# Intended later issue point for the layer-0 constant loads, and the gain-folding arithmetic split into its own step placed after the latent projections

A Trainium2 kernel in Tile, reviewed for correctness before it was run.

## The reference

~~~python
import math
import jax, jax.numpy as jnp
from jax import lax
import numpy as np
D_MODEL = 1024
BATCH = 1
SEQ = 256
DEPTH = 2
CTX_LEN = 256
GRID_W = 64
MLA_HEADS = 8
MLA_NOPE = 64
MLA_ROPE = 32
MLA_V = 64
MLA_QK = MLA_NOPE + MLA_ROPE
Q_LORA = 768
KV_LORA = 256
NA_HEADS = 8
NA_DIM = 64
NA_KH = 8
NA_KW = 16
D_FF = 4 * D_MODEL
N_BRANCH = 2
ROPE_BASE = 10000.0
ROPE_PAIRS = MLA_ROPE // 4
EPS = 1e-6
Q_BLOCK = 128
OFF_CQ = N_BRANCH * D_MODEL
OFF_CKV = OFF_CQ + Q_LORA
OFF_KR = OFF_CKV + KV_LORA
OFF_NA = OFF_KR + MLA_ROPE
IN_COLS = OFF_NA + 3 * NA_HEADS * NA_DIM
kernel_name = "hybrid_mla_natten_dit_trunk"
def rms_norm(x, g):
    xf = x.astype(jnp.float32)
    y = xf * lax.rsqrt(jnp.mean(xf * xf, axis=-1, keepdims=True) + EPS)
    return (y * g.astype(jnp.float32)).astype(x.dtype)
def modulate(h, shift, scale):
    return h * (1 + scale) + shift
def rope_half(x, ang):
    m = x.shape[-1] // 2
    x1, x2 = x[..., :m], x[..., m:]
    cos = jnp.cos(ang).astype(x.dtype)
    sin = jnp.sin(ang).astype(x.dtype)
    return jnp.concatenate([x1 * cos - x2 * sin, x1 * sin + x2 * cos], axis=-1)
def rope_2d(x, ang_r, ang_c):
    half = x.shape[-1] // 2
    return jnp.concatenate([rope_half(x[..., :half], ang_r), rope_half(x[..., half:], ang_c)], axis=-1)
def mixer_proj(h, w_in, g_qa, w_uq, g_kva, w_ukv, g_mq, g_mk, g_nq, g_nk):
    b_, s_ = h.shape[0], h.shape[1]
    p = h @ w_in
    gate_logits = p[..., :OFF_CQ]
    c_q = p[..., OFF_CQ:OFF_CKV]
    c_kv = p[..., OFF_CKV:OFF_KR]
    k_r = p[..., OFF_KR:OFF_NA]
    na = p[..., OFF_NA:].reshape(b_, s_, 3, NA_HEADS, NA_DIM)
    mq = (rms_norm(c_q, g_qa) @ w_uq).reshape(b_, s_, MLA_HEADS, MLA_QK)
    kv = (rms_norm(c_kv, g_kva) @ w_ukv).reshape(b_, s_, MLA_HEADS, MLA_NOPE + MLA_V)
    k_nope, mv = kv[..., :MLA_NOPE], kv[..., MLA_NOPE:]
    k_rope = jnp.broadcast_to(k_r[:, :, None, :], (b_, s_, MLA_HEADS, MLA_ROPE))
    mk = jnp.concatenate([k_nope, k_rope], axis=-1)
    mq = rms_norm(mq, g_mq)
    mk = rms_norm(mk, g_mk)
    nq = rms_norm(na[:, :, 0], g_nq)
    nk = rms_norm(na[:, :, 1], g_nk)
    nv = na[:, :, 2]
    return gate_logits, mq, mk, mv, nq, nk, nv
def dense_attention(q, k, v):
    scale = 1.0 / math.sqrt(q.shape[-1])
    s = jnp.einsum("bqhd,bkhd->bhqk", q, k).astype(jnp.float32) * scale
    p = jax.nn.softmax(s, axis=-1).astype(v.dtype)
    return jnp.einsum("bhqk,bkhe->bqhe", p, v)
def blocked_attention(q, k, v):
    b_, s_, h_, d_ = q.shape
    nb = s_ // Q_BLOCK
    qb = jnp.moveaxis(q.reshape(b_, nb, Q_BLOCK, h_, d_), 1, 0)
    ob = lax.map(lambda blk: dense_attention(blk, k, v), qb)
    return jnp.moveaxis(ob, 0, 1).reshape(b_, s_, h_, v.shape[-1])
def neighborhood_attention(q, k, v, k_ctx, v_ctx, rpb):
    b_, s_, h_, d_ = q.shape
    rows = s_ // GRID_W
    kh = min(NA_KH, rows)
    kw = NA_KW
    scale = 1.0 / math.sqrt(d_)
    to_grid = lambda t: t.reshape(b_, rows, GRID_W, h_, d_).transpose(1, 0, 3, 2, 4)
    q_g, k_g, v_g = to_grid(q), to_grid(k), to_grid(v)
    cols = jnp.arange(GRID_W)
    c_start = jnp.clip(cols - kw // 2, 0, GRID_W - kw)
    col_idx = c_start[:, None] + jnp.arange(kw)[None, :]
    dc_idx = col_idx - cols[:, None] + (NA_KW - 1)
    rpb_cols = rpb[:, :, dc_idx]
    def row_fn(args):
        q_r, r = args
        r_start = jnp.clip(r - kh // 2, 0, rows - kh)
        k_rows = lax.dynamic_slice_in_dim(k_g, r_start, kh, axis=0)
        v_rows = lax.dynamic_slice_in_dim(v_g, r_start, kh, axis=0)
        k_win = k_rows[:, :, :, col_idx]
        v_win = v_rows[:, :, :, col_idx]
        dr_idx = r_start + jnp.arange(kh) - r + (NA_KH - 1)
        bias = jnp.transpose(jnp.take(rpb_cols, dr_idx, axis=1), (0, 2, 1, 3))
        s_win = jnp.einsum("bhqd,ibhqjd->bhqij", q_r, k_win).astype(jnp.float32) * scale
        s_win = (s_win + bias.astype(jnp.float32)).reshape(b_, h_, GRID_W, kh * kw)
        s_ctx = jnp.einsum("bhqd,bkhd->bhqk", q_r, k_ctx).astype(jnp.float32) * scale
        p = jax.nn.softmax(jnp.concatenate([s_win, s_ctx], axis=-1), axis=-1).astype(v.dtype)
        p_win = p[..., :kh * kw].reshape(b_, h_, GRID_W, kh, kw)
        p_ctx = p[..., kh * kw:]
        return (jnp.einsum("bhqij,ibhqjd->bhqd", p_win, v_win)
                + jnp.einsum("bhqk,bkhd->bhqd", p_ctx, v_ctx))
    o = lax.map(row_fn, (q_g, jnp.arange(rows)))
    return o.transpose(1, 0, 3, 2, 4).reshape(b_, s_, h_ * d_)
def gated_merge(gate_logits, y_mla, y_na, w_mla_o, w_na_o, w_out):
    g = jax.nn.sigmoid(gate_logits.astype(jnp.float32)).astype(y_mla.dtype)
    y = g[..., :D_MODEL] * (y_mla @ w_mla_o) + g[..., D_MODEL:] * (y_na @ w_na_o)
    return y @ w_out
def squared_relu_mlp(h, w_ff1, w_ff2):
    return jnp.square(jax.nn.relu(h @ w_ff1)) @ w_ff2
def _normal(key, shape, scale):
    return jax.random.normal(key, shape, jnp.float32) * scale
def setup_inputs(seed: int = 0) -> dict:
    key = jax.random.key(seed)
    ks = jax.random.split(key, 24)
    L = DEPTH
    gain = lambda k, n: 1.0 + _normal(k, (L, n), 0.1)
    return {
        "x": _normal(ks[0], (BATCH, SEQ, D_MODEL), 1.0),
        "c": _normal(ks[1], (BATCH, D_MODEL), 1.0),
        "ctx": _normal(ks[2], (BATCH, CTX_LEN, D_MODEL), 1.0),
        "c_ctx": _normal(ks[3], (D_MODEL,), 1.0),
        "w_ada": _normal(ks[4], (L, D_MODEL, 6 * D_MODEL), D_MODEL ** -0.5),
        "b_ada": _normal(ks[5], (L, 6 * D_MODEL), 0.02),
        "g_attn": gain(ks[6], D_MODEL),
        "w_in": _normal(ks[7], (L, D_MODEL, IN_COLS), D_MODEL ** -0.5),
        "g_qa": gain(ks[8], Q_LORA),
        "w_uq": _normal(ks[9], (L, Q_LORA, MLA_HEADS * MLA_QK), Q_LORA ** -0.5),
        "g_kva": gain(ks[10], KV_LORA),
        "w_ukv": _normal(ks[11], (L, KV_LORA, MLA_HEADS * (MLA_NOPE + MLA_V)), KV_LORA ** -0.5),
        "g_mla_q": gain(ks[12], MLA_QK),
        "g_mla_k": gain(ks[13], MLA_QK),
        "g_na_q": gain(ks[14], NA_DIM),
        "g_na_k": gain(ks[15], NA_DIM),
        "rpb": _normal(ks[16], (L, NA_HEADS, 2 * NA_KH - 1, 2 * NA_KW - 1), 0.1),
        "w_mla_o": _normal(ks[17], (L, MLA_HEADS * MLA_V, D_MODEL), (MLA_HEADS * MLA_V) ** -0.5),
        "w_na_o": _normal(ks[18], (L, NA_HEADS * NA_DIM, D_MODEL), (NA_HEADS * NA_DIM) ** -0.5),
        "w_out": _normal(ks[19], (L, D_MODEL, D_MODEL), D_MODEL ** -0.5),
        "g_mlp": gain(ks[20], D_MODEL),
        "w_ff1": _normal(ks[21], (L, D_MODEL, D_FF), D_MODEL ** -0.5),
        "w_ff2": _normal(ks[22], (L, D_FF, D_MODEL), D_FF ** -0.5),
    }
def reference(x, c, ctx, c_ctx, w_ada, b_ada, g_attn, w_in, g_qa, w_uq, g_kva, w_ukv,
              g_mla_q, g_mla_k, g_na_q, g_na_k, rpb, w_mla_o, w_na_o, w_out,
              g_mlp, w_ff1, w_ff2):
    b_, s_, _ = x.shape
    l_ = ctx.shape[1]
    t = jnp.arange(s_)
    inv_freq = ROPE_BASE ** (-jnp.arange(ROPE_PAIRS, dtype=jnp.float32) / ROPE_PAIRS)
    ang_r = ((t // GRID_W).astype(jnp.float32)[:, None] * inv_freq)[:, None, :]
    ang_c = ((t % GRID_W).astype(jnp.float32)[:, None] * inv_freq)[:, None, :]
    silu_c = jax.nn.silu(c)
    silu_ctx = jax.nn.silu(c_ctx)
    x_lat, x_ctx = x, ctx
    for l in range(DEPTH):
        last = l == DEPTH - 1
        mod_lat = (silu_c @ w_ada[l] + b_ada[l])[:, None, :]
        mod_ctx = silu_ctx @ w_ada[l] + b_ada[l]
        sh1, sc1, gt1, sh2, sc2, gt2 = jnp.split(mod_lat, 6, axis=-1)
        csh1, csc1, cgt1, csh2, csc2, cgt2 = jnp.split(mod_ctx, 6, axis=-1)
        proj_w = (w_in[l], g_qa[l], w_uq[l], g_kva[l], w_ukv[l],
                  g_mla_q[l], g_mla_k[l], g_na_q[l], g_na_k[l])
        h_c = modulate(rms_norm(x_ctx, g_attn[l]), csh1, csc1)
        gl_c, mq_c, mk_c, mv_c, nq_c, nk_c, nv_c = mixer_proj(h_c, *proj_w)
        h = modulate(rms_norm(x_lat, g_attn[l]), sh1, sc1)
        gl, mq, mk, mv, nq, nk, nv = mixer_proj(h, *proj_w)
        mq = jnp.concatenate([mq[..., :MLA_NOPE], rope_2d(mq[..., MLA_NOPE:], ang_r, ang_c)], axis=-1)
        mk = jnp.concatenate([mk[..., :MLA_NOPE], rope_2d(mk[..., MLA_NOPE:], ang_r, ang_c)], axis=-1)
        y_mla = blocked_attention(mq, jnp.concatenate([mk_c, mk], axis=1),
                                  jnp.concatenate([mv_c, mv], axis=1)).reshape(b_, s_, MLA_HEADS * MLA_V)
        y_na = neighborhood_attention(nq, nk, nv, nk_c, nv_c, rpb[l])
        x_lat = x_lat + gt1 * gated_merge(gl, y_mla, y_na, w_mla_o[l], w_na_o[l], w_out[l])
        if not last:
            y_mla_c = dense_attention(mq_c, mk_c, mv_c).reshape(b_, l_, MLA_HEADS * MLA_V)
            y_na_c = dense_attention(nq_c, nk_c, nv_c).reshape(b_, l_, NA_HEADS * NA_DIM)
            x_ctx = x_ctx + cgt1 * gated_merge(gl_c, y_mla_c, y_na_c, w_mla_o[l], w_na_o[l], w_out[l])
            h2_c = modulate(rms_norm(x_ctx, g_mlp[l]), csh2, csc2)
            x_ctx = x_ctx + cgt2 * squared_relu_mlp(h2_c, w_ff1[l], w_ff2[l])
        h2 = modulate(rms_norm(x_lat, g_mlp[l]), sh2, sc2)
        x_lat = x_lat + gt2 * squared_relu_mlp(h2, w_ff1[l], w_ff2[l])
    return x_lat
_drawn_inputs = setup_inputs
def setup_inputs(seed=0):
    import zlib
    import numpy as np
    out = dict(_drawn_inputs(seed))
    spreads = {}
    factors = {'g_attn': 3.37,
     'g_qa': 8.0,
     'g_kva': 3.461,
     'g_mla_q': 8.0,
     'g_mla_k': 8.0,
     'g_na_q': 8.0,
     'g_na_k': 8.0,
     'rpb': 8.0}
    for name, (base, spread) in spreads.items():
        noise = np.random.default_rng([zlib.crc32(name.encode()), seed]).standard_normal(out[name].shape)
        drawn = base * np.exp(spread * noise) if base else spread * noise
        out[name] = __import__('jax').numpy.asarray(drawn.astype(out[name].dtype))
    for name, factor in factors.items():
        out[name] = (out[name] * factor).astype(out[name].dtype)
    return out
~~~

## The kernel before

This version passed the check below.

Parts that the change does not touch are left out, as marked.

~~~python
from contextlib import ExitStack
import concourse.bass as bass
import concourse.tile as tile
from concourse import mybir
from concourse._compat import with_exitstack
F32 = mybir.dt.float32
F32R = mybir.dt.float32r
AF = mybir.ActivationFunctionType
ALU = mybir.AluOpType
AX = mybir.AxisListType.X
D = 1024
KD = 8
DEPTH = 2
LC = 256
LX = 256
TT = LC + LX
GW = 64
ROWS = LX // GW
NH = 8
NOPE = 64
RD = 32
HD = 64
QK = NOPE + RD
QL = 768
KVL = 256
DFF = 4096
OFF_CQ = 2 * D
OFF_CKV = OFF_CQ + QL
OFF_KR = OFF_CKV + KVL
OFF_NA = OFF_KR + RD
RW = 31
RPB = 15 * RW
EPS = 1e-6
NRAW, NHL, NTMP = 5, 3, 5
NG0 = 6
CQ = ((0,1,2),(3,4,5),())
NSP = (4, 4, 4)
QSC = float(QK) ** -0.5
NSC = float(HD) ** -0.5
@with_exitstack
def trunk(ctx: ExitStack, tc, t):
    nc = tc.nc
    PSUM = bass.MemoryType.PSUM
    const = ctx.enter_context(tc.tile_pool(name="const", bufs=1))
    wp = ctx.enter_context(tc.tile_pool(name="w", bufs=1))
    act = ctx.enter_context(tc.tile_pool(name="act", bufs=1))
    sp = ctx.enter_context(tc.tile_pool(name="sp", bufs=1))
    pp = ctx.enter_context(tc.tile_pool(name="pp", bufs=1, space=PSUM))
    BANKS = {"A": 3, "B": 2, "C": 2, "D": 1}
    def ps(tag):
        return pp.tile([128, 512], F32, tag="ps" + tag, name="ps" + tag, bufs=BANKS[tag])
    cyc = [0]
    def psx():
        cyc[0] += 1
        return ps("ABACBAC"[cyc[0] % 7])
    ident = const.tile([128, 128], F32, name="ident")
    nc.sync.dma_start(out=ident, in_=t["ident"])
    rev = const.tile([128, 128], F32, name="rev")
    wmask = const.tile([128, GW], F32, name="wmask")
    ropec = const.tile([128, 2, 2, RD], F32, name="ropec")
    ropeq = const.tile([128, DEPTH, 2, 2, RD], F32, name="ropeq")
    gqr = const.tile([128, DEPTH, RD], F32, name="gqr")
    gkr = const.tile([128, DEPTH, RD], F32, name="gkr")
    gcm = const.tile([QK, DEPTH], F32, name="gcm")
    gcn = const.tile([128, DEPTH], F32, name="gcn")
    def bc(ap2d):
        return bass.AP(tensor=ap2d.tensor, offset=ap2d.offset, ap=[[0, 128]] + list(ap2d.ap))
    ones = const.tile([128, 4], F32, name="ones")
    nc.vector.memset(ones[:, 0:1], 1.0 / D)
    nc.vector.memset(ones[:, 1:2], 1.0 / QL)
    nc.vector.memset(ones[:, 2:3], 1.0 / KVL)
    nc.vector.memset(ones[:, 3:4], 1.0)
    mhalf = const.tile([128, 1], F32, name="mhalf")
    nc.vector.memset(mhalf, -0.5)
    NPR = 48 + 8 + 8 + 6 + 2
    prow = [const.tile([NPR, 128], F32, name=f"prow{l}") for l in range(DEPTH)]
    crow = const.tile([16, 128], F32, name="crow")
    pT = const.tile([128, DEPTH, NPR], F32, name="pT")
    cT = const.tile([128, 16], F32, name="cT")
    xT_d = tc.dram_tile([128, KD, TT], F32, name="xT_d")
    g_d = tc.dram_tile([128, 16, TT], F32, name="g_d")
    def mm3(out, sh, sl, mh, ml, first, last):
        nc.tensor.matmul(out, sh, mh, start=first, stop=False)
        nc.tensor.matmul(out, sh, ml, start=False, stop=False)
        nc.tensor.matmul(out, sl, mh, start=False, stop=last)
    def raw_tile():
        return wp.tile([128, 1024], F32, tag="raw", name="raw", bufs=NRAW)
    def hl_tile():
        hi = wp.tile([128, 1024], F32R, tag="whi", name="whi", bufs=NHL)
        lo = wp.tile([128, 1024], F32R, tag="wlo", name="wlo", bufs=NHL)
        return hi, lo
    def v3(tl, k, n):
        return tl[:, : k * n].rearrange("p (k n) -> p k n", k=k)
    def wraw(w, k0, kc, c0, cols, alt=None):
        raw = v3(alt() if alt else raw_tile(), kc, cols)
        nc.sync.dma_start(
            out=raw,
            in_=w[k0 * 128:(k0 + kc) * 128, c0:c0 + cols].rearrange("(k p) f -> p k f", p=128),
        )
        return raw
    def wsplit(src, k, n):
        hi, lo = hl_tile()
        hi, lo = v3(hi, k, n), v3(lo, k, n)
        nc.scalar.activation(out=hi, in_=src, func=AF.Copy)
        nc.vector.tensor_tensor(out=lo, in0=src, in1=hi.bitcast(F32), op=ALU.subtract)
        return hi, lo
    def proj_a(w, k0, kc, f0, nf, moves, cols, evac, bank=None):
        mh, ml = moves
        N = cols.stop - cols.start
        per = 8 // kc
        for f in range(0, nf, per):
            raw = wraw(w, k0, kc, (f0 + f) * 128, per * 128)
            h, lo = wsplit(raw, kc, per * 128)
            for j in range(per):
                fs = slice(j * 128, (j + 1) * 128)
                o = (ps(bank[(f + j) % len(bank)]) if bank else psx())[:, :N]
                for k in range(kc):
                    mm3(o, h[:, k, fs], lo[:, k, fs], mh(k)[:, cols], ml(k)[:, cols], k == 0, k == kc - 1)
                evac(f + j, o)
                flush()
                step()
    side = []
    def step(n=1):
        while n and side:
            if next(side[0], side) is side:
                side.pop(0)
            else:
                n -= 1
    def rsqrt(dst, src):
        n = 1
        for d in src.shape[1:]:
# ... lines 132 to 134 left out
    silu = const.tile([128, KD, 32], F32, name="silu")
    modT = [const.tile([128, 48, 2], F32, name=f"modT{l}") for l in range(DEPTH)]
    A1 = [const.tile([128, KD, 2], F32, name=f"A1_{l}") for l in range(DEPTH)]
    A2 = [const.tile([128, KD, 2], F32, name=f"A2_{l}") for l in range(DEPTH)]
    G1 = [const.tile([128, KD, 2], F32, name=f"G1_{l}") for l in range(DEPTH)]
    def mod_use(l, j, f, n, m):
        if j in (1, 4):
            go = 48 if j == 1 else 56
            A = (A1 if j == 1 else A2)[l]
# ... lines 144 to 147 left out
        if j == 2:
            nc.vector.tensor_scalar(out=G1[l][:, f:f + n, :], in0=m, scalar1=0.5, scalar2=None, op0=ALU.mult)
    def ada_unit(l, j, f, bank="C", alt=None, defer=False, n=2):
        c0 = j * 8 + f
        o = ps(bank)
        for r in range(2):
            raw = wraw(t["w_ada"][l], r * 4, 4, c0 * 128, n * 128, alt)
            for g in range(4):
                k = r * 4 + g
                nc.tensor.matmul(
                    o[32 * g:32 * g + 32, :n * 128], silu[:, k], raw[:, g],
                    start=(r == 0), stop=(r == 1),
                    tile_position=(0, 32 * g),
                )
        s = sp.tile([128, 256], F32, tag="ada", name="ada", bufs=2)
        nc.scalar.activation(out=s[:, :n * 128], in_=o[:, :n * 128], func=AF.Copy)
        def second():
            o2 = ps(bank)
            for b in range(n):
                nc.tensor.transpose(o2[:, b * 128:(b + 1) * 128], s[:, b * 128:(b + 1) * 128], ident)
            m = modT[l][:, c0:c0 + n, :]
            nc.vector.tensor_reduce(
# ... lines 170 to 179 left out
    def ada_side(parts, acc):
        for l, j in parts:
            a = acc()
            for k in range(KD):
                raw = wraw(t["w_ada"][l], k, 1, j * D, D)[:, 0]
                for z in range(2):
                    sc = silu[:, k, z:z + 1]
                    if k == 0:
                        nc.vector.tensor_scalar(out=a[:, z], in0=raw, scalar1=sc, scalar2=None, op0=ALU.mult)
                    else:
                        nc.vector.scalar_tensor_tensor(out=a[:, z], in0=raw, scalar=sc, in1=a[:, z],
# ... lines 191 to 193 left out
            for g in range(4):
                nc.tensor.matmul(o[32 * g:32 * g + 32, :], ones[:, 3:4].to_broadcast([128, 32]),
                                 a[:, g // 2, g % 2 * 512:g % 2 * 512 + 512], start=True, stop=True,
                                 tile_position=(0, 32 * g))
            s = sp.tile([128, TT], F32, tag="tmp", name="ada", bufs=NTMP)
# ... lines 199 to 201 left out
            for b in range(4):
                nc.tensor.transpose(o[:, b * 128:(b + 1) * 128], s[:, b * 128:(b + 1) * 128], ident)
            m = modT[l][:, j * 8:j * 8 + 8, :]
            o = o.rearrange("p (b z h i) -> p z h b i", b=4, z=2, h=2)[:, :, :, :, 0]
# ... lines 206 to 210 left out
    def r_tok(acc, T, col):
        nt = T // 128
        o = ps("D")
        for i in range(nt):
            nc.tensor.matmul(o[:, i:i + 1], acc[:, i * 128:(i + 1) * 128], ones[:, col:col + 1],
                             start=True, stop=True)
        ms = sp.tile([128, 4], F32, tag="ms", name="ms", bufs=2)
        nc.vector.tensor_scalar(out=ms[:, :nt], in0=o[:, :nt], scalar1=EPS, scalar2=None, op0=ALU.add)
        r = sp.tile([128, 4], F32, tag="rt", name="rt", bufs=4)
        rsqrt(r[:, :nt], ms[:, :nt])
        return r
    def r_bcast(r, T, bank="D"):
        o = ps(bank)
        for i in range(T // 128):
            nc.tensor.matmul(o[:, i * 128:(i + 1) * 128], r[:, i:i + 1].to_broadcast([128, 128]), ident,
                             start=True, stop=True)
        return o
    def sumsq(xT, T):
        acc = sp.tile([128, TT], F32, tag="acc", name="acc", bufs=2)
        for k in range(KD):
            sq = sp.tile([128, TT], F32, tag="tmp", name="sq", bufs=NTMP)
# ... lines 232 to 237 left out
    def norm_apply(k, xT, R, A, SH, hh, hl, streams):
        T = streams[-1][1].stop
        u = sp.tile([128, TT], F32, tag="tmp", name="u", bufs=NTMP)
# ... lines 241 to 248 left out
    def atile(tag, T=TT, dt=F32R, n=8):
        a = act.tile([128, 4096], dt, tag=tag, name=tag, bufs=2 if tag in "hG" else 1)
# ... lines 251 to 257 left out
    def rows_t(l):
        o = ps("D")
        nc.tensor.transpose(o[:, :NPR], prow[l], ident[:NPR, :NPR])
        nc.vector.tensor_copy(pT[:, l, :], o[:, :NPR])
    warm = const.tile([128, 1], F32, name="warm")
# ... lines 263 to 266 left out
    xpool = pre_ctx.enter_context(tc.tile_pool(name="pre", bufs=1))
    xT = xpool.tile([128, KD, TT], F32, name="xT")
    gcm2 = xpool.tile([NOPE, DEPTH], F32, name="gcm2")
    gcn2 = xpool.tile([128, DEPTH], F32, name="gcn2")
    xrow = act.tile([128, 4096], F32, tag="G", name="xrow", bufs=2).rearrange("p (i d) -> p i d", i=4)
    for i in range(4):
        src = t["ctx"] if i < 2 else t["x"]
        nc.sync.dma_start(out=xrow[:, i], in_=src[0, (i % 2) * 128:(i % 2 + 1) * 128, :])
    load_rows(0, nc.scalar)
    o = ps("D")
    nc.tensor.transpose(o[:, :16], crow, ident[:16, :16])
    nc.vector.tensor_copy(cT, o[:, :16])
    nc.vector.memset(silu, 0.0)
    e = const.tile([128, 16], F32, name="e")
    nc.scalar.activation(out=e, in_=cT, func=AF.Exp, scale=-1.0)
    nc.vector.tensor_scalar(out=e, in0=e, scalar1=1.0, scalar2=None, op0=ALU.add)
    nc.vector.reciprocal(out=e, in_=e)
    for z in range(2):
        cs = slice(8 - 8 * z, 16 - 8 * z)
        nc.vector.tensor_tensor(out=silu[:, :, z], in0=cT[:, cs], in1=e[:, cs], op=ALU.mult)
    rows_t(0)
    def late_consts():
        dma = nc.gpsimd.dma_start
        dma(out=gqr, in_=bc(t["g_mla_q"][:, NOPE:QK]))
        dma(out=gkr, in_=bc(t["g_mla_k"][:, NOPE:QK]))
        dma(out=ropec, in_=t["rope"])
        dma(out=gcm[0:NOPE, :], in_=t["g_mla_q"][:, 0:NOPE].rearrange("l d -> d l"))
        dma(out=gcm2, in_=t["g_mla_k"][:, 0:NOPE].rearrange("l d -> d l"))
        for z in (0, HD):
            dma(out=gcn[z:z + HD, :], in_=t["g_na_q"].rearrange("l d -> d l"))
            dma(out=gcn2[z:z + HD, :], in_=t["g_na_k"].rearrange("l d -> d l"))
        dma(out=rev, in_=t["rev"])
        dma(out=wmask, in_=t["wmask"])
        load_rows(1, nc.gpsimd)
        keep, v = tc.keep_in_program_order, nc.vector
        keep(v.memset(gcm[NOPE:QK, :], 1.0))
        keep(v.tensor_scalar(out=gqr, in0=gqr, scalar1=QSC, scalar2=None, op0=ALU.mult))
        keep(v.scalar_tensor_tensor(out=gcm[0:NOPE], in0=gcm[0:NOPE], scalar=QSC, in1=gcm2, op0=ALU.mult, op1=ALU.mult))
        keep(v.scalar_tensor_tensor(out=gcn, in0=gcn, scalar=NSC, in1=gcn2, op0=ALU.mult, op1=ALU.mult))
        for l in range(DEPTH):
            keep(v.tensor_tensor(out=ropeq[:, l].rearrange("p a b d -> p (a b) d"),
                                 in0=ropec.rearrange("p a b d -> p (a b) d"),
                                 in1=gqr[:, l, :].unsqueeze(1).to_broadcast([128, 4, RD]), op=ALU.mult))
    def load_xT(k):
        o = ps("AAABBABA"[k])
        for i in range(4):
            nc.tensor.transpose(o[:, i * 128:(i + 1) * 128], xrow[:, i, k * 128:(k + 1) * 128], ident)
        if k % 2:
            nc.vector.tensor_copy(xT[:, k, :], o)
        else:
            nc.scalar.activation(out=xT[:, k, :], in_=o, func=AF.Copy)
    for k in range(KD):
        load_xT(k)
    ss0 = const.tile([128, 4], F32, name="ss0")
    for i in range(4):
        junk = xpool.tile([128, D], F32, tag="junk", name="junk", bufs=1)
        nc.scalar.activation(out=junk, in_=xrow[:, i], func=AF.Square, accum_out=ss0[:, i:i + 1])
    nc.vector.tensor_scalar(out=ss0, in0=ss0, scalar1=1.0 / D, scalar2=EPS, op0=ALU.mult, op1=ALU.add)
    r0 = sp.tile([128, 4], F32, tag="rt", name="rt", bufs=4)
    r0_ins = rsqrt(r0, ss0)
    R0p = r_bcast(r0, TT, "A")
    R0 = sp.tile([128, TT], F32, tag="acc", name="R0", bufs=2)
    nc.vector.tensor_copy(R0, R0p)
    spare = act.tile([128, 6144], F32, tag="M", name="spare", bufs=1).rearrange("p (i n) -> p i n", i=6)
    nalt = [0]
    def alt():
        nalt[0] += 1
        return spare[:, nalt[0] % 6]
    both = [(0, slice(0, LC)), (1, slice(LC, TT))]
    fill = []
    def filler(n, bank="C"):
        flush()
        for _ in range(min(n, len(fill))):
            ada_unit(*fill.pop(0), bank, None, True)
    def rms_x(xT, T, n):
        n = min(n, len(fill))
        left = list(range(6))
        if n:
            sp_ = act.tile([128, 6144], F32, tag="M", name="spare", bufs=1).rearrange("p (i n) -> p i n", i=6)
        done = [0]
        def unit():
            pend = list(ada_late)
            ada_late.clear()
            if done[0] < n:
                done[0] += 1
                ada_unit(*fill.pop(0), "C", lambda: sp_[:, left.pop(0)] if left else raw_tile(), True)
            for p in pend:
                p()
        acc = sumsq(xT, T)
        unit()
        unit()
        r = r_tok(acc, T, 0)
        unit()
        R = r_bcast(r, T)
# ... lines 361 to 366 left out
    for l in range(DEPTH):
        last = l == DEPTH - 1
        c_lat = slice(LC, TT)
        c_all = slice(0, TT)
        c_q = c_lat if last else c_all
        TQ = c_q.stop - c_q.start
        q0 = c_q.start // 128
        nq = TQ // 128
        w_in = t["w_in"][l]
        SH1, SH2, GT2 = modT[l][:, 0:8, :], modT[l][:, 24:32, :], modT[l][:, 40:48, :]
        if l == 0:
            R = R0
        else:
            R = rms_x(xT, TT, NSP[2])
        hh, hl = atile("h"), atile("h")
        cqp = [ps("A"), ps("A"), ps("A"), ps("B"), ps("B"), ps("C") if l else ps("C")]
        groups = ((0, 1), (1, 1), (2, 2), (4, 2), (6, 2)) if l == 0 else ((0, 2), (2, 2), (4, 2), (6, 2))
        def ada2(gi):
            if l == 0 and gi < len(groups):
                k, n = groups[gi]
                ada_unit(0, 1, k, "C", alt, n=n)
                ada_unit(0, 0, k, "D", alt, n=n)
        ada2(0)
        for gi, (k0, n) in enumerate(groups):
            ks = range(k0, k0 + n)
            raws = [wraw(w_in, k, 1, OFF_CQ, QL) for k in ks]
            ada2(gi + 1)
            for k, raw in zip(ks, raws):
                norm_apply(k, xT, R, A1[l], SH1, hh, hl, both)
                wh, wl = wsplit(raw, 1, QL)
                for f in range(6):
                    fs = slice(f * 128, (f + 1) * 128)
                    mm3(cqp[f][:, :TQ], wh[:, 0, fs], wl[:, 0, fs], hh[:, k, c_q], hl[:, k, c_q],
                        k == 0, k == KD - 1)
        if l == 0:
            fill += [(1, j, f) for j in (4,3,5) for f in range(0, 8, 2)]
        if l == 0:
            with tc.issue_after(r0_ins.ins):
                late_consts()
        nc.sync.dma_start(out=xT_d, in_=xT)
        pre_ctx.close()
        ap_ctx = ExitStack()
        ap = ap_ctx.enter_context(tc.tile_pool(name=f"attn{l}", bufs=1))
        ch, cl = atile("G"), atile("G")
        def lat_evac(f, g, src, cols, acc, first):
            n = cols.stop - cols.start
            sq = acc if first else sp.tile([128, TT], F32, tag="tmp", name="sq", bufs=NTMP)
            nc.scalar.activation(out=sq[:, :n], in_=src, func=AF.Square)
            if not first:
                nc.vector.tensor_tensor(out=acc[:, :n], in0=acc[:, :n], in1=sq[:, :n], op=ALU.add)
            nc.scalar.activation(out=ch[:, f, cols], in_=src, func=AF.Copy, scale=g)
            nc.vector.scalar_tensor_tensor(out=cl[:, f, cols], in0=src, scalar=g,
                                           in1=ch[:, f, cols].bitcast(F32), op0=ALU.mult, op1=ALU.subtract)
        mqk = act.tile([128, 6144], F32, tag="M", name="mqk", bufs=1)
        mqk = mqk.rearrange("p (t h d) -> p t h d", t=8, h=NH)
        mq, mk = mqk[:, 0:4], mqk[:, 4:8]
        mv = ap.tile([128, 4, NH, HD], F32, tag="v", name="mv", bufs=1)
        kr = ap.tile([128, 4, RD], F32, tag="kr", name="kr", bufs=1)
        krs = ap.tile([128, 4], F32, tag="krs", name="krs", bufs=1)
        def proj_b(load, nk, act_h, act_l, toks, N, evac, banks=("AA", "AA")):
            tiles = [load(i) for i in range(nk)]
            total = sum(len(x[2]) for x in tiles)
            for p0 in range(0, len(toks), 2):
                pair = toks[p0:p0 + 2]
                outs = [ps(b)[:, :N] for b in banks[p0 // 2]]
                n = 0
                for wh, wl, ks in tiles:
                    for j, k in enumerate(ks):
                        for o, tk in zip(outs, pair):
                            cs = slice(tk * 128, (tk + 1) * 128)
                            mm3(o, act_h(k)[:, cs], act_l(k)[:, cs], wh[:, j], wl[:, j], n == 0, n == total - 1)
# ... lines 438 to 440 left out
        H = lambda k: hh[:, k]
# ... lines 442 to 448 left out
        def small(tag, n=8, bufs=4):
            return sp.tile([128, n], F32, tag=tag, name=tag, bufs=bufs)
        def sqt():
            return sp.tile([128, TT], F32, tag="tmp", name="sq", bufs=NTMP)
# ... lines 453 to 456 left out
        def fin_r(dst, ss, dim):
            nc.gpsimd.tensor_scalar(out=ss, in0=ss, scalar1=1.0 / dim, scalar2=EPS, op0=ALU.mult, op1=ALU.add)
            rsqrt(dst, ss)
        def hstat(name):
            return ap.tile([128, 4, NH], F32, name=name)
        def rope(z, tab, lt, n):
            a = sp.tile([128, 256], F32, tag="ro", name="ro", bufs=2)[:, :n * RD].rearrange("p (h d) -> p h d", h=n)
            b = sp.tile([128, 256], F32, tag="ro", name="ro", bufs=2)[:, :n * RD].rearrange("p (h d) -> p h d", h=n)
# ... lines 465 to 474 left out
        accq = sp.tile([128, TT], F32, tag="acc", name="accq", bufs=2)
        for q in range(6):
            lat_evac(q, pT[:, l, 64 + q:65 + q], cqp[q][:, :TQ], c_q, accq, q == 0)
        kvss = ap.tile([128, 4], F32, name="kvss")
# ... lines 479 to 483 left out
        def ckv_evac(tk, o):
            z = sp.tile([128, TT], F32, tag="tmp", name="ckt", bufs=NTMP)
            nc.vector.tensor_copy(z[:, :KVL], o[:, :KVL])
            sq = sqt()
            nc.scalar.activation(out=sq[:, :KVL], in_=o[:, :KVL], func=AF.Square, accum_out=kvss[:, tk:tk + 1])
            nc.scalar.activation(out=sq[:, KVL:KVL + RD], in_=o[:, KVL:], func=AF.Square, accum_out=krs[:, tk:tk + 1])
            nc.vector.tensor_tensor(out=kr[:, tk], in0=o[:, KVL:], in1=gkr[:, l, :], op=ALU.mult)
            if tk >= 2:
                rope(kr[:, tk:tk + 1, :], ropec, tk - 2, 1)
            ckt[tk] = z
            if tk % 2:
                ts = slice((tk - 1) * 128, (tk + 1) * 128)
                o2 = ps("C")
                for f in range(2):
                    for i in range(2):
                        nc.tensor.transpose(o2[:, f * 256 + i * 128:f * 256 + (i + 1) * 128],
                                            ckt[tk - 1 + i][:, f * 128:(f + 1) * 128], ident)
                for f in range(2):
                    src, g = o2[:, f * 256:(f + 1) * 256], pT[:, l, 70 + f:71 + f]
                    nc.scalar.activation(out=ch[:, 6 + f, ts], in_=src, func=AF.Copy, scale=g)
                    nc.vector.scalar_tensor_tensor(out=cl[:, 6 + f, ts], in0=src, scalar=g,
                                                   in1=ch[:, 6 + f, ts].bitcast(F32), op0=ALU.mult, op1=ALU.subtract)
        proj_b(ckv_load, 3, H, Lo, [0, 1, 2, 3], KVL + RD, ckv_evac, ("CD", "AA"))
        rq = r_tok(accq, TQ, 1)
        rk = ap.tile([128, 4], F32, name="rk")
        fin_r(rk, kvss, KVL)
        def gate_evac(f, o):
            g = sp.tile([128, TT], F32, tag="tmp", name="g", bufs=NTMP)
            nc.scalar.activation(out=g[:, :TQ], in_=o, func=AF.Tanh, scale=0.5)
            nc.scalar.dma_start(out=g_d[:, f, :TQ], in_=g[:, :TQ])
        ngate = [0]
        def gates(n, bank="A"):
            for _ in range(n):
                f = ngate[0]
                proj_a(w_in, 0, KD, f, 1, (H, Lo), c_q, lambda _, o: gate_evac(f, o), bank)
                ngate[0] += 1
        qrs, krr, krz = hstat("qrs"), hstat("krr"), hstat("krz")
        def q_stat(tk):
            fin_r(qrs[:, tk, :], qrs[:, tk, :], QK)
            nc.gpsimd.tensor_scalar(out=qrs[:, tk, :], in0=qrs[:, tk, :], scalar1=rq[:, tk - q0:tk - q0 + 1],
                                    scalar2=0.0, op0=ALU.mult, op1=ALU.add)
        def q_fin(tk):
            z = mq[:, tk, :, NOPE:QK]
            if tk >= 2:
                rope(z, ropeq[:, l], tk - 2, NH)
            else:
                nc.gpsimd.tensor_tensor(out=z, in0=z, in1=gqr[:, l, :].unsqueeze(1).to_broadcast([128, NH, RD]),
                                        op=ALU.mult)
        def k_stat(tk):
            ss = krr[:, tk, :]
            nc.gpsimd.tensor_scalar(out=ss, in0=ss, scalar1=krs[:, tk:tk + 1], scalar2=0.0, op0=ALU.add, op1=ALU.add)
            fin_r(krr[:, tk, :], ss, QK)
            nc.gpsimd.tensor_scalar(out=krz[:, tk, :], in0=krr[:, tk, :], scalar1=rk[:, tk:tk + 1], scalar2=0.0,
                                    op0=ALU.mult, op1=ALU.add)
        for h0, n in ((0, 3), (3, 3), (6, 2)):
            def evac(tk, o):
                dst = mq[:, tk, h0:h0 + n, :]
                nc.scalar.activation(out=dst, in_=o.rearrange("p (h d) -> p h d", h=n), func=AF.Copy)
                head_ss(qrs[:, tk, h0:h0 + n], dst, n, QK, rq[:, tk - q0:tk - q0 + 1])
                if h0 == 6:
                    q_stat(tk)
            proj_b(loader(t["w_uq"][l], 0, h0 * QK, n * QK, 3, 2), 2, lambda k: ch[:, k], lambda k: cl[:, k],
                   list(range(q0, 4)), n * QK, evac)
        for hf in range(2):
            def evac(tk, o):
                hs = slice(hf * 4, (hf + 1) * 4)
                src = o.rearrange("p (h d) -> p h d", h=4)
                rs = rk[:, tk:tk + 1]
                dst = mk[:, tk, hs, 0:NOPE]
                nc.vector.tensor_copy(dst, src[:, :, 0:NOPE])
# ... lines 554 to 570 left out
        def qk_tile():
            return ap.tile([128, 512], F32R, tag="qk", name="qk", bufs=8)
        def split_ps(hi, lo, src, g=None):
            if g is None:
                nc.scalar.activation(out=hi, in_=src, func=AF.Copy)
                nc.vector.tensor_tensor(out=lo, in0=src, in1=hi.bitcast(F32), op=ALU.subtract)
# ... lines 577 to 580 left out
        def prep_mla(h):
            o = ps("C")
            for tk in range(q0, 4):
                nc.tensor.transpose(o[:QK, tk * 128:(tk + 1) * 128], mq[:, tk, h, :], ident)
            qh, ql = qk_tile(), qk_tile()
            split_ps(qh[:QK, c_q], ql[:QK, c_q], o[:QK, c_q], gcm[:, l:l + 1])
            o = ps("C")
            for tk in range(4):
                nc.tensor.transpose(o[:QK, tk * 128:(tk + 1) * 128], mk[:, tk, h, :], ident)
            kh, kl = qk_tile(), qk_tile()
            split_ps(kh[:QK, :], kl[:QK, :], o[:QK, :])
# ... lines 592 to 597 left out
        def prep_na(h):
            if h % 2 == 0:
                cs = slice(h * HD, (h + 2) * HD)
                o = ps("C")
                for tk in range(q0, 4):
                    nc.tensor.transpose(o[:, tk * 128:(tk + 1) * 128], nqk[:, tk, cs], rev if tk >= 2 else ident)
                qh, ql = qk_tile(), qk_tile()
                split_ps(qh[:, c_q], ql[:, c_q], o[:, c_q], gcn[:, l:l + 1])
                o = ps("C")
                for tk in range(4):
                    nc.tensor.transpose(o[:, tk * 128:(tk + 1) * 128], nqk[:, 4 + tk, cs], ident)
                kh, kl = qk_tile(), qk_tile()
                split_ps(kh, kl, o)
                na_pair[0] = (qh, ql, kh, kl)
            bias = ap.tile([128, 2, ROWS, GW], F32, tag="bias", name="bias", bufs=2)
            for row in range(ROWS):
                src = bass.AP(tensor=t["rpb"].tensor, offset=(l * NH + h) * RPB + (7 - row) * RW + 15 - (GW - 1),
                              ap=[[1, GW], [RW, ROWS], [1, GW]])
                pr = (row % 2) * 64
# ... lines 617 to 628 left out
        def soft(p, score, toks, K, perm):
            P = []
            for tk in toks:
# ... lines 632 to 635 left out
                pt = ap.tile([128, TT], F32, tag="P", name="P", bufs=4)
# ... lines 637 to 645 left out
                nc.vector.reciprocal(out=ri, in_=s)
                nc.vector.tensor_scalar(out=pt[:, :K], in0=pt[:, :K], scalar1=ri, scalar2=None, op0=ALU.mult)
                P.append(pt)
            out = []
            for kp in range(K // 256):
                o = ps("C")
                for kt in range(2):
                    for i, pt in enumerate(P):
                        nc.tensor.transpose(o[:, kt * 256 + i * 128:kt * 256 + (i + 1) * 128],
                                            pt[:, (kp * 2 + kt) * 128:(kp * 2 + kt + 1) * 128], perm if K == TT else ident)
                pT_ = ap.tile([128, 2, 256], F32, tag="PT", name="PT", bufs=4)
# ... lines 657 to 662 left out
        def attend(prep, score, vsel, ev, perm):
            groups = ([] if last else [([0, 1], LC, 0)]) + [([2, 3], TT, 1)]
            nxt = prep(0)
            for hp in range(NH // 2):
# ... lines 667 to 669 left out
                for gi, (toks, K, st) in enumerate(groups):
# ... lines 671 to 676 left out
                    for kt in range(nkt):
                        def av(z, tr):
                            return nc.tensor.matmul(
                                yo[z * 64:(z + 1) * 64, oc], vsel(kt, 2 * hp + z), tr[kt // 2][:, kt % 2, :],
                                start=kt == 0, stop=kt == nkt - 1, tile_position=(0, z * 64))
                        first = av(1, tb)
                        with tc.issue_after(first.ins):
                            av(0, ta)
                ev(hp, yo[:, c_q])
        yv = act.tile([128, 4096], F32, tag="G", name="yv", bufs=2)
# ... lines 687 to 691 left out
        nqk = act.tile([128, 4096], F32, tag="G", name="nqk", bufs=2).rearrange("p (t n) -> p t n", t=8)
        nrs = ap.tile([128, 8, NH], F32, name="nrs")
# ... lines 694 to 710 left out
        if l == 0:
            side.append(ada_side(((0, 2), (0, 4)), lambda: ap.tile([128, 2, D], F32, tag="v", name="ada", bufs=1)))
# ... lines 713 to 715 left out
        ym = act.tile([128, 6144], F32R, tag="M", name="ym", bufs=1).rearrange("p (z k n) -> p z k n", z=3, k=4)
# ... lines 717 to 725 left out
        po = po_ctx.enter_context(tc.tile_pool(name=f"post{l}", bufs=1))
        xT = po.tile([128, KD, TQ], F32, name="xT")
        gh, gl = atile("h", TQ), atile("h", TQ)
        y1l = po.tile([128, 8 * TQ], F32R, tag="fl", name="y1l", bufs=1)[:, :2048].rearrange("p (k n) -> p k n", k=4)
# ... lines 730 to 734 left out
        if l == 0:
            acc1 = lambda: po.tile([128, 2, D], F32, tag="gx", name="ada", bufs=2)
            side.append(ada_side(((0, 3), (0, 5)), acc1))
        def gate_load(f):
            g = po.tile([128, 2, 2, TQ], F32, tag="gx", name="g2", bufs=2 if l == 0 else 3)
# ... lines 740 to 743 left out
        for f in range(0, 8, 2):
# ... lines 745 to 748 left out
            for j in range(2):
                zs = [None, None]
                fs = slice(j * 128, (j + 1) * 128)
                g2 = g2f[:, :, j]
# ... lines 753 to 762 left out
                m = sp.tile([128, TT], F32, tag="tmp", name="m", bufs=NTMP)
# ... lines 764 to 768 left out
            if f < 4:
                g2s.append(gate_load(f + 4))
        streams = [(1, slice(0, LX))] if last else both
        loc = slice(0, TQ)
        def res_add(gate):
# ... lines 774 to 781 left out
        R = rms_x(xT, TQ, NSP[l])
        mh, ml = atile("G", TQ), atile("G", TQ)
        for k in range(KD):
            norm_apply(k, xT, R, A2[l], SH2, mh, ml, streams)
        def ff1(g):
            if g % 2 == 1:
                ah, al = atile("h", TQ), atile("h", TQ)
            else:
                ah = act.tile([128, 4096], F32R, tag="M", name="fa", bufs=1)[:, :8 * TQ].rearrange("p (k n) -> p k n", k=8)
                al = po.tile([128, 8 * TQ], F32R, tag="fl", name="fl", bufs=1).rearrange("p (k n) -> p k n", k=8)
            def ev(f, o):
                r = sp.tile([128, TT], F32, tag="tmp", name="r", bufs=NTMP)
                nc.scalar.activation(out=r[:, :TQ], in_=o, func=AF.Relu)
                s = sp.tile([128, TT], F32, tag="tmp", name="s", bufs=NTMP)
                nc.vector.tensor_tensor(out=s[:, :TQ], in0=r[:, :TQ], in1=r[:, :TQ], op=ALU.mult)
                nc.scalar.activation(out=ah[:, f, :], in_=s[:, :TQ], func=AF.Copy)
                nc.gpsimd.tensor_tensor(out=al[:, f, :], in0=s[:, :TQ], in1=ah[:, f, :].bitcast(F32), op=ALU.subtract)
            proj_a(t["w_ff1"][l], 0, KD, g * 8, 8, (lambda k: mh[:, k], lambda k: ml[:, k]), loc, ev,
                   "ACCD" if last else None)
            return ah, al
        def ff2(g, a):
            proj_a(t["w_ff2"][l], g * 8, 8, 0, 8, (lambda k: a[0][:, k], lambda k: a[1][:, k]), loc, res_add(GT2))
        if last:
            yo = [[ps(b) for b in "AB"] for _ in range(2)]
            xtok = po.tile([128, 2, D], F32, name="xtok")
            g2row = po.tile([128, D], F32, name="g2row")
        def to_tokens():
            for f in range(0, KD, 2):
                o = ps("C")
                for j in range(2):
                    for i in range(2):
                        nc.tensor.transpose(o[:, i * 256 + j * 128:i * 256 + (j + 1) * 128],
                                            xT[:, f + j, i * 128:(i + 1) * 128], ident)
                nc.scalar.activation(out=xtok[:, :, f * 128:(f + 2) * 128],
                                     in_=o.rearrange("p (i n) -> p i n", i=2), func=AF.Copy)
            for h in range(2):
                o = ps("C")
                for f in range(4):
                    nc.tensor.matmul(o[:, f * 128:(f + 1) * 128], GT2[:, h * 4 + f, 1:2].to_broadcast([128, 128]), ident,
                                     start=True, stop=True)
                nc.vector.tensor_copy(g2row[:, h * 512:(h + 1) * 512], o)
        def ff2_tok(g, a):
            for k in range(8):
# ... lines 825 to 827 left out
                for i in range(2):
                    ts = slice(i * 128, (i + 1) * 128)
                    for j in range(2):
                        js = slice(j * 512, (j + 1) * 512)
                        mm3(yo[i][j], a[0][:, k, ts], a[1][:, k, ts], wh[:, 0, js], wl[:, 0, js], first, end)
                        if end:
                            xo = po.tile([128, 512], F32, tag="xo", name="xo", bufs=4)
# ... lines 835 to 837 left out
        if l == 0:
            side.append(ada_side(((1, 1), (1, 0), (1, 2)), acc1))
        second = ff2_tok if last else ff2
        prev = ff1(0)
        if last:
            to_tokens()
        for g in range(1, 4):
# ... lines 845 to 852 left out
_INS = ["x", "c", "ctx", "c_ctx", "w_ada", "b_ada", "g_attn", "w_in", "g_qa", "w_uq", "g_kva", "w_ukv",
        "g_mla_q", "g_mla_k", "g_na_q", "g_na_k", "rpb", "w_mla_o", "w_na_o", "w_out", "g_mlp", "w_ff1", "w_ff2"]
def _consts():
# ... lines 856 to 858 left out
    tok = np.arange(LX)
    ar = (tok // GW).astype(np.float32)[:, None] * inv
    ac = (tok % GW).astype(np.float32)[:, None] * inv
    cr, sr, cc, sc = (f(a).astype(np.float32) for a in (ar, ac) for f in (np.cos, np.sin))
    C = np.concatenate([cr, cr, cc, cc], 1)
    S = np.concatenate([sr, -sr, sc, -sc], 1)
    rope = np.stack([C, S], 1).reshape(2, 128, 2, RD).transpose(1, 0, 2, 3)
    col = np.arange(GW)
    st = np.clip(col - 8, 0, GW - 16)
    ok = (col[None, :] >= st[:, None]) & (col[None, :] < st[:, None] + 16)
    m = np.where(ok, np.float32(0), np.float32(-1e30)).astype(np.float32)[::-1]
    z = np.zeros((GW, GW), np.float32)
# ... lines 871 to 877 left out
def kernel(**inputs):
# ... lines 879 to 882 left out
    from concourse.bass_utils import run_bass_kernel_spmd as _run
    nc = _bacc.Bacc("TRN2", target_bir_lowering=False, num_devices=1)
    arrays, t = {}, {}
    src = {n: _np.ascontiguousarray(inputs[n]) for n in _INS}
    src.update(_consts())
    for name, a in src.items():
        arrays[f"in_{name}_dram"] = a
        t[name] = nc.dram_tensor(f"in_{name}_dram", a.shape, _mybir.dt.from_np(a.dtype), kind="ExternalInput").ap()
    t["out"] = nc.dram_tensor("out_0_dram", (1, LX, D), F32, kind="ExternalOutput").ap()
    with _tile.TileContext(nc) as tc:
        trunk(tc, t)
    r = _run(nc, [arrays], core_ids=[0])
    return r.results[0]["out_0_dram"]
~~~

## The change

The small constant loads (rope tables, gains, masks, second-layer rows) should no longer compete with the first weight loads, so they are meant to be tied to a matmul of the layer-0 `c_q` projection (k == 5) instead of the first rsqrt. The VectorE work that folds scales and gains into `gqr`, `gcm`, `gcn` and `ropeq` moves into `late_gains()`. It runs after the `ckv` projection, just before its first consumers, so VectorE does not stall on DMAs that have not landed. The arithmetic itself is unchanged.

~~~diff
--- before.py
+++ after.py
@@ -78,12 +78,13 @@
     pT = const.tile([128, DEPTH, NPR], F32, name="pT")
     cT = const.tile([128, 16], F32, name="cT")
     xT_d = tc.dram_tile([128, KD, TT], F32, name="xT_d")
     g_d = tc.dram_tile([128, 16, TT], F32, name="g_d")
+    mm_last = [None]
     def mm3(out, sh, sl, mh, ml, first, last):
         nc.tensor.matmul(out, sh, mh, start=first, stop=False)
         nc.tensor.matmul(out, sh, ml, start=False, stop=False)
-        nc.tensor.matmul(out, sl, mh, start=False, stop=last)
+        mm_last[0] = nc.tensor.matmul(out, sl, mh, start=False, stop=last)
     def raw_tile():
         return wp.tile([128, 1024], F32, tag="raw", name="raw", bufs=NRAW)
     def hl_tile():
         hi = wp.tile([128, 1024], F32R, tag="whi", name="whi", bufs=NHL)
@@ -297,8 +298,9 @@
             dma(out=gcn2[z:z + HD, :], in_=t["g_na_k"].rearrange("l d -> d l"))
         dma(out=rev, in_=t["rev"])
         dma(out=wmask, in_=t["wmask"])
         load_rows(1, nc.gpsimd)
+    def late_gains():
         keep, v = tc.keep_in_program_order, nc.vector
         keep(v.memset(gcm[NOPE:QK, :], 1.0))
         keep(v.tensor_scalar(out=gqr, in0=gqr, scalar1=QSC, scalar2=None, op0=ALU.mult))
         keep(v.scalar_tensor_tensor(out=gcm[0:NOPE], in0=gcm[0:NOPE], scalar=QSC, in1=gcm2, op0=ALU.mult, op1=ALU.mult))
@@ -322,9 +324,9 @@
         junk = xpool.tile([128, D], F32, tag="junk", name="junk", bufs=1)
         nc.scalar.activation(out=junk, in_=xrow[:, i], func=AF.Square, accum_out=ss0[:, i:i + 1])
     nc.vector.tensor_scalar(out=ss0, in0=ss0, scalar1=1.0 / D, scalar2=EPS, op0=ALU.mult, op1=ALU.add)
     r0 = sp.tile([128, 4], F32, tag="rt", name="rt", bufs=4)
-    r0_ins = rsqrt(r0, ss0)
+    rsqrt(r0, ss0)
     R0p = r_bcast(r0, TT, "A")
     R0 = sp.tile([128, TT], F32, tag="acc", name="R0", bufs=2)
     nc.vector.tensor_copy(R0, R0p)
     spare = act.tile([128, 6144], F32, tag="M", name="spare", bufs=1).rearrange("p (i n) -> p i n", i=6)
@@ -397,12 +399,14 @@
                 for f in range(6):
                     fs = slice(f * 128, (f + 1) * 128)
                     mm3(cqp[f][:, :TQ], wh[:, 0, fs], wl[:, 0, fs], hh[:, k, c_q], hl[:, k, c_q],
                         k == 0, k == KD - 1)
+                if k == 5:
+                    late_after = mm_last[0]
         if l == 0:
             fill += [(1, j, f) for j in (4,3,5) for f in range(0, 8, 2)]
         if l == 0:
-            with tc.issue_after(r0_ins.ins):
+            with tc.issue_after(late_after.ins):
                 late_consts()
         nc.sync.dma_start(out=xT_d, in_=xT)
         pre_ctx.close()
         ap_ctx = ExitStack()
@@ -516,8 +520,10 @@
             for _ in range(n):
                 f = ngate[0]
                 proj_a(w_in, 0, KD, f, 1, (H, Lo), c_q, lambda _, o: gate_evac(f, o), bank)
                 ngate[0] += 1
+        if l == 0:
+            late_gains()
         qrs, krr, krz = hstat("qrs"), hstat("krr"), hstat("krz")
         def q_stat(tk):
             fin_r(qrs[:, tk, :], qrs[:, tk, :], QK)
             nc.gpsimd.tensor_scalar(out=qrs[:, tk, :], in0=qrs[:, tk, :], scalar1=rq[:, tk - q0:tk - q0 + 1],
~~~

## The check

The check is the build for the chip, then a run in the instruction-level simulator with its race detector on. The run must end, and the outputs must be finite and agree with the reference within bounds. The ways it can end:

A. it passes
B. a data race: two accesses to the same memory (SBUF, PSUM or DRAM) that nothing orders, a PSUM bank conflict among them
C. a semaphore race: a wait that different increments can meet, or an increment or clear that is not ordered with a wait and can change what the wait sees
D. deadlock or hang: instructions wait on each other for ever, whether the build finds the cycle, the simulator stops, or the run times out
E. NaN or inf turns up in an output or on the way
F. wrong values: finite, but they differ from the reference by more than the check allows
G. a read of memory that was never written or still holds another tile's data, or an access out of bounds
H. the build refuses the kernel: no space, an operand or instruction that the hardware rules do not allow, or a check of the builder such as low-precision accumulation
I. the chip stops the program with an error

## The review, before the run

**Least trusted: `gcm2` and `gcn2` in `late_gains()`.** Both come from the temporary pool: `gcm2 = xpool.tile(...)` and `gcn2 = xpool.tile(...)`, with `xpool = pre_ctx.enter_context(tc.tile_pool(name="pre", bufs=1))`. Before the change, both `scalar_tensor_tensor` ops that read them were traced inside `late_consts()`, ahead of `pre_ctx.close()`. Now only the DMAs that fill them come before the close.

The reads come after `pre_ctx.close()`, after `ap` ("attn0") is opened, and after `ckv_evac` and `fin_r` have written `kvss`, `krs`, `kr` and `rk` from `ap`. This is a use after the pool was closed.

**Can the two pools be apart in SBUF?**
- Fixed pools, per partition: `w` is 20 + 12 + 12 = 44 KiB. `act` is 32 + 32 + 24 = 88 KiB. `sp` is about 19 KiB and `const` about 8 KiB. The total is near 159 KiB.
- "pre" needs 16 KiB for `xT` and 4 KiB for `junk`, plus the two gain tiles.
- "attn0" needs v 8, qk 16, bias 4, P 8 and PT 8 KiB, plus small tiles, about 45 KiB.
- All three come to more than the roughly 208 KiB usable on trn2 (the Trainium skill, SBUF page). "attn0" must therefore reuse the space of "pre".

**What orders the reuse?** A tile's release depends on all its accessors, so the release of `gcm2`/`gcn2` now waits for `late_gains`. Those ops are wrapped in `keep(...)`, that is `tc.keep_in_program_order`, on VectorE. They sit behind `nc.vector.tensor_tensor(out=kr[:, tk], ...)`, which writes an "attn0" tile.

If "attn0" gets its space only when all of "pre" is released, the cycle closes. The `kr` write waits for the "pre" release, which waits for the `gcm2` read, which may wait in VectorE order for the `kr` write. The build would report that as a deadlock.

Two other endings are possible. The tracer may reject a tile whose pool is closed. If release goes by overlapping bytes instead, `kr` overlaps only `xT`, while `gcm2` near 16 to 20 KiB overlaps a later `qk` slot. That slot is written after `ropeq` has been consumed, so the values could survive.

**`issue_after(late_after.ins)`.** `mm_last[0]` is a matmul, so the edge applies to TensorE instructions traced in the block. The `late_consts()` lines shown are all GpSimd DMAs, and `load_rows(1, nc.gpsimd)` is given that queue. The block probably adds no edge, and the loads may issue earlier than intended. That affects timing only, since data dependencies on the destinations remain.

`late_after` is always bound. The layer-0 groups are (0,1),(1,1),(2,2),(4,2),(6,2), and k = 5 lies in (4,2). `mm3` has run six times for that k, so `mm_last[0]` is set. The `.ins` use matches `first.ins` in `attend`.

**Checked and found safe**
- `gqr` and `ropeq` are consumed in `q_fin`, called after the later `w_uq` work. `late_gains()` is traced before `qrs`, so RAW order holds.
- `gcm` and `gcn` are consumed in `prep_mla`/`prep_na`, later still. The `1.0` memset covers rows 64 to 95 and the DMA covers rows 0 to 63.
- `ckv_evac` reads `gkr` and the raw `ropec`, both plain DMA results. It needs nothing from `late_gains`.
- `late_gains()` is guarded by `l == 0`, so the scales apply once for both layers.
- `r0_ins` has no remaining use; `rsqrt(r0, ss0)` still runs.
- PSUM banks, start/stop flags and tag rotation are untouched. `mm3` issues the same three matmuls.
- No dtype, shape or numeric expression changes.

The one open suspicion is the closed pool, and no line closes it. A build-time cycle is the most likely form, with a direct refusal close behind.

A 0.14, B 0.06, C 0.01, D 0.31, E 0.02, F 0.04, G 0.16, H 0.25, I 0.01

Forecast: D

## The result

The version deadlocked.

~~~text
DeadlockException: Deadlock detected!
Tile psD_876 (needed by I-877, InstMatmult from kernel.py::216) is waiting for a slot of tag 'psD' (without tag= or offset=, a tile's tag is its name) of pool 'pp' (bufs=1); all of that tag's slots are held by psD_719.
Tile whi_1475 (needed by I-1477, InstActivation from kernel.py::105) is waiting for a slot of tag 'whi' (without tag= or offset=, a tile's tag is its name) of pool 'w' (bufs=3); all of that tag's slots are held by whi_1223, whi_1277, whi_1441.
Tile psB_1445 (needed by I-1446, InstMatmult from kernel.py::84) is waiting for a slot of tag 'psB' (without tag= or offset=, a tile's tag is its name) of pool 'pp' (bufs=2); all of that tag's slots are held by psB_1377, psB_1411.
Tile raw_2522 (needed by I-2523, InstDMACopy from kernel.py::97) is waiting for a slot of tag 'raw' (without tag= or offset=, a tile's tag is its name) of pool 'w' (bufs=5); all of that tag's slots are held by raw_1473, raw_1507, raw_1541, raw_2394, raw_2400.
If the tiles on a line above must be live at the same time, raise bufs= for their tag or give some of them another tag.
  line 898, in kernel: with _tile.TileContext(nc) as tc:
~~~

## The repair

A later version passed the same check. Against the failing version:

~~~diff
--- before.py
+++ after.py
@@ -261,20 +261,20 @@
         nc.tensor.transpose(o[:, :NPR], prow[l], ident[:NPR, :NPR])
         nc.vector.tensor_copy(pT[:, l, :], o[:, :NPR])
     warm = const.tile([128, 1], F32, name="warm")
     nc.scalar.activation(out=warm, in_=mhalf, func=AF.Exp)
     nc.sync.dma_start(out=crow[0:8, :], in_=t["c"][0].rearrange("(r q) -> r q", q=128))
     nc.sync.dma_start(out=crow[8:16, :], in_=t["c_ctx"].rearrange("(r q) -> r q", q=128))
     pre_ctx = ExitStack()
     xpool = pre_ctx.enter_context(tc.tile_pool(name="pre", bufs=1))
     xT = xpool.tile([128, KD, TT], F32, name="xT")
-    gcm2 = xpool.tile([NOPE, DEPTH], F32, name="gcm2")
-    gcn2 = xpool.tile([128, DEPTH], F32, name="gcn2")
+    gcm2 = const.tile([NOPE, DEPTH], F32, name="gcm2")
+    gcn2 = const.tile([128, DEPTH], F32, name="gcn2")
     xrow = act.tile([128, 4096], F32, tag="G", name="xrow", bufs=2).rearrange("p (i d) -> p i d", i=4)
     for i in range(4):
         src = t["ctx"] if i < 2 else t["x"]
         nc.sync.dma_start(out=xrow[:, i], in_=src[0, (i % 2) * 128:(i % 2 + 1) * 128, :])
     load_rows(0, nc.scalar)
     o = ps("D")
     nc.tensor.transpose(o[:, :16], crow, ident[:16, :16])
     nc.vector.tensor_copy(cT, o[:, :16])
     nc.vector.memset(silu, 0.0)
~~~

## Why

**The fault.** `gcm2` and `gcn2` live in the short-lived pool "pre": `xpool = pre_ctx.enter_context(tc.tile_pool(name="pre", bufs=1))`. Before the change, everything that read them was traced inside `late_consts()`, ahead of `pre_ctx.close()`. The change moves those two `scalar_tensor_tensor` reads into `late_gains()`. That call comes after the close, after pool "attn0" is opened, and after the `ckv` projection and `rq = r_tok(accq, TQ, 1)`.

A tile is released only after all its accessors, so "pre" now stays partly held until `late_gains()` has run. The pool sizes come to roughly 159 KiB fixed, 20 KiB for "pre" and 45 KiB for "attn0" per partition. That exceeds the usable SBUF, so "attn0" has to reuse some of the bytes of "pre".

**The message.** Line 216 is the matmul in `r_tok`. I-877 belongs to the first `r_tok` call in the code, the one for `rq`; the other calls are in `rms_x`, which layer 0 first reaches much later. The last `ps("D")` shown before it is in `proj_b(ckv_load, ..., ("CD", "AA"))`: the second output of the first token pair, which is token 1. Tag `psD` has one slot, so that tile is psD_719. From 719 to 876, about 96 matmuls and four evacuations fit the gap.

In code order the holder psD_719 comes first, then the waiter psD_876, then `late_gains()`. The cycle is:

1. psD_719 is freed after `ckv_evac` has read it. Three of those reads write "attn0" tiles: `accum_out=kvss[:, tk:tk + 1]`, `accum_out=krs[:, tk:tk + 1]` and `out=kr[:, tk]`.
2. Those "attn0" tiles wait for the space of "pre".
3. "pre" waits for the reads of `gcm2` and `gcn2` in `late_gains()`.
4. Those reads are wrapped in `keep(...)` on VectorE. They stand behind earlier VectorE work: `nc.vector.tensor_scalar(out=ms[:, :nt], in0=o[:, :nt], ...)` in `r_tok`.
5. That `tensor_scalar` needs psD_876, which waits for psD_719.

The `whi`, `psB` and `raw` tiles in the message have higher numbers than I-877. They look like later work held up by the same stop, and the repair changes none of their counts.

**The repair.** Only two lines change: `gcm2 = const.tile(...)` and `gcn2 = const.tile(...)`. Both tiles then live for the whole kernel, so no read shown after `pre_ctx.close()` holds "pre", and step 3 disappears. This cures the fault, since the late read is now of a tile still owned by an open pool.

The repaired version keeps `late_gains()` in its late place, the `keep` calls, `mm_last`, the new `issue_after(late_after.ins)` and `BANKS["D"] = 1`. None of these is enough to deadlock by itself. The tool's advice to raise `bufs=` was not needed.

**Not settled.** The message prints no wait for pool space, so step 2 is inferred from the repair. Whether an "attn0" tile waits for the whole of "pre" or only for overlapping bytes is not shown. The exact reach of `keep_in_program_order` is inferred from its name and from the deadlock. Calling `late_gains()` before `pre_ctx.close()` should also break the cycle (not run).

## On a chip

The build stopped, so no program reached a chip, and nothing shown tells what one would do. By the space sum, the two pools share real bytes, though which "attn0" tile takes those of `gcm2` or `gcn2` is not shown. Honouring every order cannot progress, while dropping the wait for "pre" could let an "attn0" tile overwrite `gcm2` or `gcn2` before they are read.

## The review in hindsight

The review named the cause and chose the right letter. The step that decided it: "A tile's release depends on all its accessors, so the release of `gcm2`/`gcn2` now waits for `late_gains`", joined to the `keep(...)` order on VectorE, with the space sum showing that "attn0" must reuse "pre".

Its cycle ran through `kr` alone. The tool's first line shows a second link that it did not trace: `r_tok` also stands ahead of `late_gains()` and takes the single `psD` slot after `ckv`. The line "PSUM banks, start/stop flags and tag rotation are untouched" is true of the diff. It does not cover the moved reads, which now stand behind the `psD` wait of `r_tok`.

The remark that `ckv_evac` "needs nothing from `late_gains`" holds for data only; by the review's own argument it needs the space that `late_gains` frees.

## What to carry to other kernels

When instructions are moved later, list every tile they read and the pool each belongs to; a read moved past the pool's close can keep that pool's space from its successor. Then look at what stands between the close and the moved read on the same engine: if any of it writes the successor pool and the order is fixed, the build can deadlock. The tool may name only a PSUM or weight slot, so ask why the holder was not released before raising `bufs=`. A small tile needed across the boundary belongs in a pool that outlives it.
